# A change to a kernel

A Trainium2 kernel in Tile for eight cores. Each change is traced through the code before it is run; then its result is given, and at the end why.

## The inputs

From the reference program:

~~~python
D_MODEL = 1024
BATCH = 1
SEQ = 1024
DEPTH = 2
CTX_LEN = 256
GRID_W = 64
HGRN_HEADS = 8
HGRN_HEAD_DIM = D_MODEL // HGRN_HEADS
CHUNK = 64
CONV_WIDTH = 3
FFN_HIDDEN = ((8 * D_MODEL + 3 * 256 - 1) // (3 * 256)) * 256
N_HGRN_LAYERS = (DEPTH + 1) // 2
N_CONV_LAYERS = DEPTH // 2
N_MOD = 6
EPS = 1e-6
F_FLOOR = 1e-6
kernel_name = "hybrid_hgrn2_shortconv_dit_trunk"
_drawn_inputs = setup_float32
def setup_float32(seed: int = 0) -> dict:
    key = jax.random.key(0)
    ks = jax.random.split(key, 16)
    d = D_MODEL
    def nrm(k, shape, scale):
        return scale * jax.random.normal(k, shape, jnp.float32)
    return {
        "x": nrm(ks[0], (BATCH, SEQ, d), 1.0),
        "c": nrm(ks[1], (BATCH, d), 1.0),
        "ctx": nrm(ks[2], (BATCH, CTX_LEN, d), 1.0),
        "c_ctx": nrm(ks[3], (d,), 1.0),
        "ada_w": nrm(ks[4], (DEPTH, d, N_MOD * d), 0.5 * d ** -0.5),
        "ada_b": nrm(ks[5], (DEPTH, N_MOD * d), 0.01),
        "norm_w": 1.0 + nrm(ks[6], (DEPTH, 4, d), 0.05),
        "hgrn_w_in": nrm(ks[7], (N_HGRN_LAYERS, d, 5 * d), d ** -0.5),
        "hgrn_w_out": nrm(ks[8], (N_HGRN_LAYERS, d, d), d ** -0.5),
        "hgrn_gnorm": 1.0 + nrm(ks[9], (N_HGRN_LAYERS, HGRN_HEAD_DIM), 0.05),
        "hgrn_lb": 1.0 + nrm(ks[10], (N_HGRN_LAYERS, HGRN_HEADS * HGRN_HEAD_DIM), 0.5),
        "conv_w_in": nrm(ks[11], (N_CONV_LAYERS, d, 3 * d), d ** -0.5),
        "conv_w": nrm(ks[12], (N_CONV_LAYERS, CONV_WIDTH, d), CONV_WIDTH ** -0.5),
        "conv_w_out": nrm(ks[13], (N_CONV_LAYERS, d, d), d ** -0.5),
        "ffn_w_in": nrm(ks[14], (DEPTH, d, 2 * FFN_HIDDEN), d ** -0.5),
        "ffn_w_out": nrm(ks[15], (DEPTH, FFN_HIDDEN, d), FFN_HIDDEN ** -0.5),
    }
def setup_float32(seed=0):
    import zlib
    import numpy as np
    out = dict(_drawn_inputs(seed))
    spreads = {}
    factors = {'ctx': 37.297, 'c_ctx': 26.881, 'hgrn_gnorm': 8.731}
    for name, (base, spread) in spreads.items():
        noise = np.random.default_rng([zlib.crc32(name.encode()), seed]).standard_normal(out[name].shape)
        drawn = base * np.exp(spread * noise) if base else spread * noise
        out[name] = __import__('jax').numpy.asarray(drawn.astype(out[name].dtype))
    for name, factor in factors.items():
        out[name] = (out[name] * factor).astype(out[name].dtype)
    return out
def setup_inputs():
    return {k: jnp.asarray(v).astype(jnp.bfloat16) for k, v in setup_float32(0).items()}
~~~

## The kernel

This version passes the check below. Parts that the changes do not touch are left out, as marked.

~~~python
import numpy as np
import ml_dtypes
# ... lines 3 to 8 stand in the diff
F32 = mybir.dt.float32
BF = mybir.dt.bfloat16
I32 = mybir.dt.int32
U8 = mybir.dt.uint8
ALL = [list(range(8))]
PSUM = bass.MemoryType.PSUM
EPS = 1e-6
def input_shard_spec():
    return {
        "ffn_w_out": (None, "hbm", None),
        "conv_w_out": (None, "hbm", None),
        "conv_w": (None, None, "hbm"),
# ... lines 21 to 34 stand in the diff
    par = pid % 2
    V, ACT, PE, PL = nc.vector, nc.scalar, nc.tensor, nc.gpsimd
    pc = tc.alloc_tile_pool(name="pc", bufs=1)
    pH = tc.alloc_tile_pool(name="pH", bufs=1, side="right")
    pA = tc.alloc_tile_pool(name="pA", bufs=1, side="right")
    a2a = pc.tile([128, 8, 128], BF, name="a2a")
    G1 = pc.tile([128, 8, 2, 2], F32, name="G1")
    G2 = pc.tile([128, 8, 10], F32, name="G2")
# ... lines 43 to 52 stand in the diff
    V.memset(ones[:], 1.0)
    with tc.collective(replica_groups=ALL, shared_outs=shared, sems=30) as cc:
        semi = iter(range(30))
        def p2p(dst, src, acq):
            s = cc.sems[next(semi)]
            for arm in tc.SwitchCoreId([mybir.EngineType.Pool], n=128):
# ... lines 59 to 61 left out
                cc.remote_dma(dst, src, remote_sem=s, pid=peer.pnc, routing_id=peer.rid, dma_engine_mask=m)
            cc.wait_inc(s, 16, acquire=[acq])
        def newton(pool, ss, shape, n, tag):
            m = pool.tile(shape, F32, name=tag + "m", tag=tag + "m")
            V.tensor_scalar(m[:], ss, 1.0 / n, EPS, A.mult, A.add)
            t = pool.tile(shape, F32, name=tag + "t", tag=tag + "t")
            y = pool.tile(shape, F32, name=tag + "y", tag=tag + "y")
            V.tensor_scalar(y[:].bitcast(I32), m[:].bitcast(I32), -0.5, 0x5f3759df, A.mult, A.add)
            for _ in range(2):
                V.scalar_tensor_tensor(t[:], y[:], -0.5, y[:], A.mult, A.mult)
                V.tensor_tensor(t[:], t[:], m[:], A.mult)
                V.scalar_tensor_tensor(y[:], t[:], 1.5, y[:], A.add, A.mult)
            return y
        ps = tc.alloc_tile_pool(name="ps1", bufs=1, space=PSUM)
        def mmt():
            return ps.tile([128, 512], F32, name="mm", tag="mm", bufs=3)
        def sct(n=64):
            return ps.tile([128, 8, n], F32, name="sc", tag="sc", bufs=2)
        def tpt():
# ... lines 81 to 89 stand in the diff
            issued.append(i)
        pdma = nc.gpsimd.dma_start
        sdma = nc.sync.dma_start
        cr = pA.tile([16, 128], BF, name="cr")
        sdma(cr[0:8, :], ins["c"][0].rearrange("(j p) -> j p", p=128))
# ... lines 95 to 106 stand in the diff
        pdma(abr[:], ins["ada_b"].rearrange("l (j p) -> (l j) p", p=128))
        W = [pA.tile([128, 8, 128], BF, name=f"W{t}") for t in range(5)]
        win = ins["hgrn_w_in"][0].rearrange("(j p) f -> p j f", p=128)
        for t in (2, 0, 3):
            dma(W[t][:], win[:, :, bass.ds(t * 1024 + pid * 128, 128)])
        cvr = pA.tile([13, 128], BF, name="cvr")
        pdma(cvr[0:12, :], ins["conv_w"][0].rearrange("w (j p) -> (w j) p", p=128))
# ... lines 114 to 133 stand in the diff
            for j in range(4):
                for g in range(2):
                    dma(t[:, j, g, :], w[:, 4 * q + j, bass.ds(par * 1408 + g * 2816, 1408)])
            return t
        def ffn_out_load(l, pool, tag):
            t = pool.tile([128, 11, 1024], BF, name=f"fo{l}", tag=tag)
            w = ins["ffn_w_out"][l].rearrange("(j p) f -> p j f", p=128)
# ... lines 141 to 153 stand in the diff
                PE.matmul(mp[:, blk * 2:blk * 2 + 2], ada0[:, j, blk * 128:(blk + 1) * 128], scT[:, :, j],
                          start=(j == 0), stop=(j == 7))
        m1 = pA.tile([128, 2, 2], F32, name="m1")
        V.tensor_copy(m1[:].rearrange("p a b -> p (a b)"), mp[:, 0:4])
# ... lines 158 to 169 stand in the diff
        cn = pA.tile([32, 1024], BF, name="cn")
        V.tensor_scalar(cn[:], cown[:], r[0:32, 1:2], None, A.mult)
# ... lines 172 to 177 stand in the diff
        ab = cst[:, 64:160]
        mod1 = pH.tile([128, 2, 16], F32, name="mod1")
# ... lines 180 to 218 stand in the diff
        cols = [(0, 256), (256, 768), (768, 1280)]
        def gate_evac(p, d, n):
            lo, hi = cols[n]
# ... lines 222 to 273 stand in the diff
                for q in range(4):
                    o = c * 128 + q * 32
                    ov, rv = t[q * 32:(q + 1) * 32, c, :], rhs[:, o:o + 32]
                    if view is not None:
# ... lines 278 to 342 stand in the diff
            ACT.activation(KT[d][:, 0:2, :].rearrange("p a b -> p (a b)"), tp[:, 0:256], AF.Copy)
# ... lines 344 to 371 stand in the diff
                        ab[:, 16:48].rearrange("p (r k) -> p r k", r=8), A.add)
        V.tensor_tensor(mL1[:].rearrange("p a b -> p (a b)").rearrange("p (r k) -> p r k", r=8), G2[:, :, 4:10],
                        ab[:, 48:96].rearrange("p (r k) -> p r k", r=8), A.add)
# ... lines 375 to 379 left out
        for k, (g, n1, n2, sc, sh) in enumerate(spec):
            gw = pc.tile([128, 8], F32, name=f"gw{k}")
            V.tensor_tensor(gw[:], g, n1, A.mult)
            av = None
            if n2 is not None:
# ... lines 385 to 446 stand in the diff
        ps = tc.alloc_tile_pool(name="ps2", bufs=1, space=PSUM)
        cwin = pD.tile([128, 8, 3, 512], BF, name="cwin")
        cw = ins["conv_w_in"][0].rearrange("(j p) f -> p j f", p=128)
# ... lines 450 to 460 stand in the diff
            return pD.tile([128, 8, 64], dt, name=name, tag=name, bufs=2)
        def bc(v):
            return v.unsqueeze(2).to_broadcast([128, 8, 64])
        def rms(srcs, tag):
            sq = act_t("sq", BF)
            st = ps.tile([128, 64], F32, name="st", tag="st", bufs=2)
# ... lines 467 to 472 left out
        def chain(h, stage, ys):
            gw, av, sh = seq[stage]
            xr = xres[:, :, h * 64:(h + 1) * 64]
            yg = act_t("yg")
            E = V if stage == 0 else PL
            for k in range(2):
                E.tensor_tensor(yg[:, 4 * k:4 * k + 4], ys[k], gw[:, 4 * k:4 * k + 4].unsqueeze(2).to_broadcast([128, 4, 64]), A.mult)
# ... lines 480 to 499 stand in the diff
            hc = hcs[stage][h]
            V.tensor_tensor(hc[:, 0], t[:], bc(sh), A.add)
            p2p(hc[:, 1], hc[:, 0], hc[:, 1])
        def outproj(h, stage, wo_t, at, n):
            yp = ypt()
            ysum = act_t("ysum")
            for k in range(2):
                for j in range(4):
                    for i in range(n):
                        jo = 4 * k + j
# ... lines 510 to 518 left out
        def ffn(h, stage, win_t, wo_t):
            hc = hcs[stage][h]
            at = pD.tile([128, 11, 128], BF, name="at", tag="at", bufs=2)
            for i in range(11):
                p = ps.tile([128, 2, 128], F32, name="f1", tag="f1", bufs=2)
                for g in range(2):
# ... lines 525 to 531 stand in the diff
        us = []
        for k in range(2):
            u = pD.tile([128, 2, 66], F32, name=f"u{k}")
            V.memset(u[:], 0.0)
# ... lines 536 to 542 stand in the diff
                    for j in range(8):
                        PE.matmul(p[:, g], cwin[:, j, g, i * 128:(i + 1) * 128],
                                  hc[:, :, j, :], start=(j == 0), stop=(j == 7))
                cs = pD.tile([128, 2, 64], F32, name="cs", tag="cs", bufs=2)
# ... lines 547 to 549 left out
                t = pD.tile([128, 2, 64], F32, name="ctmp", tag="ctmp", bufs=2)
                ACT.activation(t[:], u[:, :, 0:64], AF.Copy, scale=cvw[:, 0, i:i + 1])
                V.scalar_tensor_tensor(t[:], u[:, :, 1:65], cvw[:, 1, i:i + 1], t[:], A.mult, A.add)
                V.scalar_tensor_tensor(t[:], u[:, :, 2:66], cvw[:, 2, i:i + 1], t[:], A.mult, A.add)
# ... lines 554 to 565 stand in the diff
                    ys = ffn(h, 0, f0in, f0out)
                elif stage == 2:
                    ys = conv(h, 1)
                else:
                    if h == 0:
                        f1in.append(fin_load(1, 1, pc, "fA0"))
                        f1out = ffn_out_load(1, pc, "fA1")
                    ys = ffn(h, 2, f1in, f1out)
                chain(h, stage, ys)
# ... lines 575 to 579 stand in the diff
~~~

## The check

Each version is built for the chip and then run in the instruction-level simulator with its race detector on. The run must end, and the outputs must be finite and agree with the reference within bounds. A version can fail by a data race, a semaphore race, a deadlock, NaN or inf, wrong values, a read of memory that it has not written, or a refusal by the build. The simulator fills memory that was never written with NaN and refuses most reads of bytes that still belong to an earlier tile. Tile gives a tile its slot at its first write; tiles of one tag take their slots in the order in which the code first writes them, while other ready work may be reordered; a deadlock over slots is found when the kernel is built. The race detector takes semaphore waits and drains, with what follows from them, as order. Queue order serves between TensorE's matmuls and transposes, except in the row-tile case below; on another engine it does not order a compute instruction's write after an earlier compute instruction's read, whatever the distance. It also counts as data races, when nothing orders them, two engines on one PSUM bank and 32-partition quadrant, reads included; two matmuls from different row tiles of one tiling mode into one bank and quadrant; and two Pool instructions in which different Q7 cores both read or both write the same 16 partitions, the cores being counted from each operand's start partition. A wait on an engine's compute instruction covers its earlier compute instructions. Most reads of SBUF or PSUM bytes last written under another tensor's name are refused, padding included.

## Change 1, to the kernel above

~~~diff
--- before.py
+++ after.py
@@ -3,6 +3,7 @@
 import concourse.bass as bass
 import concourse.tile as tile
 from concourse import mybir
+from concourse.masks import make_identity
 from concourse.libnrt import PhysicalAddress, get_dma_mask_from_physical
 A = mybir.AluOpType
 AF = mybir.ActivationFunctionType
@@ -21,14 +22,12 @@
     }
 def kernel(tc, ins, outs):
     nc = tc.nc
-    ident_np = np.eye(128, dtype=ml_dtypes.bfloat16)
     ii, tt = np.arange(128)[:, None] % 32, np.arange(256)[None, :] % 32
     mask_np = np.zeros((128, 5, 256), np.uint8)
     for l in range(5):
         b = 1 << l
         mask_np[:, l, :] = (ii // (2 * b) == tt // (2 * b)) & (ii // b != tt // b)
     dmask_np = (ii == tt).astype(ml_dtypes.bfloat16)
-    ident_d = nc.inline_tensor(ident_np, "ident_c")
     mask_d = nc.inline_tensor(mask_np, "mask_c")
     dmask_d = nc.inline_tensor(dmask_np, "dmask_c")
     pid = nc.sync.partition_id()
@@ -43,10 +42,11 @@
     hcs = [[pc.tile([128, 2, 8, 64], BF, name=f"hc{s}{h}") for h in range(2)] for s in range(3)]
     yrs = [[[pc.tile([128, 4, 64], BF, name=f"yr{s}{h}{k}") for k in range(2)] for h in range(2)] for s in range(3)]
     hx = [pA.tile([128, 8, 4, 160], BF, name=f"hx{k}") for k in range(2)]
-    pdr = tc.alloc_tile_pool(name="pdr", bufs=1, space=bass.MemoryType.DRAM)
-    fin = [pdr.tile([64, 8, 1024], BF, name=f"fin{h}") for h in range(2)]
-    shared = [a2a[:], G1[:], G2[:], hx[0][:], hx[1][:]] + [t[:, 1] for p in hcs for t in p] + [t[:] for p in yrs for q in p for t in q] + [t[:] for t in fin]
+    wf = pc.tile([128, 8, 1024], BF, name="wf")
+    barG = pc.tile([128, 8, 1], F32, name="barG")
+    shared = [a2a[:], G1[:], G2[:], hx[0][:], hx[1][:]] + [t[:, 1] for p in hcs for t in p] + [t[:] for p in yrs for q in p for t in q] + [wf[:], barG[:]]
     ident = pc.tile([128, 128], BF, name="ident")
+    make_identity(nc, ident[:])
     mask = pH.tile([128, 5, 256], U8, name="mask")
     dmask = pH.tile([128, 256], BF, name="dmask")
     ones = pc.tile([128, 128], BF, name="ones")
@@ -81,9 +81,16 @@
             return ps.tile([128, 1024], BF, name="tp", tag="tp", bufs=3)
         DEPTH = 3
         issued = []
+        hold = []
+        ET = mybir.EngineType
+        ms = tc.manual_schedule(engines={ET.PE, ET.Activation, ET.DVE, ET.Pool})
+        ms.__enter__()
         def dma(out, in_):
             i = nc.sync.dma_start(out, in_)
             i = getattr(i, "ins", i)
+            if hold:
+                tc.add_manual_dep(i, hold.pop().name, mybir.DependencyInfo(
+                    mybir.DependencyClass.Sync, mybir.DependencyReason.DATA), reason="after the gather is ready")
             if len(issued) >= DEPTH:
                 tc.add_manual_dep(i, issued[-DEPTH].name, mybir.DependencyInfo(
                     mybir.DependencyClass.Sync, mybir.DependencyReason.DATA), reason="pace")
@@ -95,12 +102,11 @@
         sdma(cr[8:16, :], ins["c_ctx"][:].rearrange("(j p) -> j p", p=128))
         xown = pH.tile([128, 1024], BF, name="xown")
         sdma(xown[:], ins["x"][0, bass.ds(pid * 128, 128), :])
+        cown = pA.tile([32, 1024], BF, name="cown")
+        sdma(cown[:], ins["ctx"][0, bass.ds(pid * 32, 32), :])
         ada0 = pA.tile([128, 8, 256], BF, name="ada0")
         adaw = [ins["ada_w"][l].rearrange("(j p) f -> p j f", p=128) for l in range(2)]
         sdma(ada0[:], adaw[0][:, :, bass.ds(pid * 256, 256)])
-        cown = pA.tile([32, 1024], BF, name="cown")
-        sdma(cown[:], ins["ctx"][0, bass.ds(pid * 32, 32), :])
-        pdma(ident[:], ident_d[:, :])
         nwr = pA.tile([64, 128], BF, name="nwr")
         pdma(nwr[:], ins["norm_w"].rearrange("l n (j p) -> (l n j) p", p=128))
         abr = pA.tile([96, 128], BF, name="abr")
@@ -114,20 +120,6 @@
         pdma(cvr[12:13, :], ins["hgrn_gnorm"][:, :])
         pdma(mask[:], mask_d[:, :, :])
         pdma(dmask[:], dmask_d[:, :])
-        for t in (1, 4):
-            dma(W[t][:], win[:, :, bass.ds(t * 1024 + pid * 128, 128)])
-        adc = []
-        for q in range(5):
-            t = pA.tile([128, 8, 256], BF, name=f"adc{q}", tag="adc", bufs=2)
-            if q < 2:
-                dma(t[:], adaw[0][:, :, bass.ds(pid * 512 + 2048 + 256 * q, 256)])
-            else:
-                dma(t[:], adaw[1][:, :, bass.ds(pid * 768 + 256 * (q - 2), 256)])
-            adc.append(t)
-        wout = pc.tile([128, 8, 1024], BF, name="wout", tag="wout")
-        wo_d = ins["hgrn_w_out"][0].rearrange("(j p) f -> p j f", p=128)
-        for q in range(4):
-            dma(wout[:, 2 * q:2 * q + 2, :], wo_d[:, 2 * q:2 * q + 2, :])
         def fin_load(l, q, pool, tag):
             t = pool.tile([128, 4, 2, 1408], BF, name=f"fi{l}{q}", tag=tag)
             w = ins["ffn_w_in"][l].rearrange("(j p) f -> p j f", p=128)
@@ -141,13 +133,18 @@
             for k in range(0, 11, 2):
                 dma(t[:, k:min(11, k + 2), :], w[:, k:min(11, k + 2), :])
             return t
-        f0in = [fin_load(0, q, pc, f"fA{q}") for q in range(2)]
         tp = tpt()
         PE.transpose(tp[:, 0:16], cr[:, :], ident[0:16, 0:16])
         csig = pA.tile([128, 16], F32, name="csig")
         ACT.activation(csig[:], tp[:, 0:16], AF.Sigmoid)
         scT = pA.tile([128, 2, 8], BF, name="scT")
         V.tensor_tensor(scT[:].rearrange("p a b -> p (a b)"), tp[:, 0:16], csig[:], A.mult)
+        ssx = pA.tile([128, 2], F32, name="ssx")
+        V.memset(ssx[:], 1.0)
+        junk = pA.tile([128, 1024], BF, name="junk")
+        junk2 = pA.tile([32, 1024], BF, name="junk2")
+        ACT.activation(junk[:], xown[:], AF.Square, accum_out=ssx[:, 0:1])
+        V.scalar_tensor_tensor(junk2[:], cown[:], 1.0, cown[:], A.mult, A.mult, accum_out=ssx[0:32, 1:2])
         mp = mmt()
         for blk in range(2):
             for j in range(8):
@@ -158,12 +155,6 @@
         s = cc.sems[next(semi)]
         inc = cc.remote_dma_broadcast_einops(G1[:], m1[:], remote_sem=s, repeat="R p a b -> S p R a b")
         cc.wait_inc(s, inc, acquire=[G1[:]])
-        ssx = pA.tile([128, 2], F32, name="ssx")
-        V.memset(ssx[:], 1.0)
-        junk = pA.tile([128, 1024], BF, name="junk")
-        junk2 = pA.tile([32, 1024], BF, name="junk2")
-        ACT.activation(junk[:], xown[:], AF.Square, accum_out=ssx[:, 0:1])
-        V.scalar_tensor_tensor(junk2[:], cown[:], 1.0, cown[:], A.mult, A.mult, accum_out=ssx[0:32, 1:2])
         r = newton(pA, ssx[:], [128, 2], 1024.0, "nx")
         xn = pA.tile([128, 1024], BF, name="xn")
         V.tensor_scalar(xn[:], xown[:], r[:, 0:1], None, A.mult)
@@ -172,6 +163,12 @@
         tp = tpt()
         PE.transpose(tp[:, 0:64], nwr[:, :], ident[0:64, 0:64])
         PE.transpose(tp[:, 64:160], abr[:, :], ident[0:96, 0:96])
+        tx = tpt()
+        tcx = tpt()
+        for j in range(8):
+            PE.transpose(tx[:, j * 128:(j + 1) * 128], xn[:, j * 128:(j + 1) * 128], ident[:])
+        for j in range(8):
+            PE.transpose(tcx[:, j * 32:(j + 1) * 32], cn[:, j * 128:(j + 1) * 128], ident[0:32, 0:32])
         cst = pc.tile([128, 160], F32, name="cst")
         V.tensor_copy(cst[:], tp[:, 0:160])
         nw = cst[:, 0:64].rearrange("p (l n j) -> p l n j", l=2, n=4)
@@ -180,39 +177,49 @@
         aS = pH.tile([128, 2, 8], F32, name="aS")
         for c in range(2):
             V.tensor_tensor(mod1[:, c, :], G1[:].rearrange("p r a b -> p (r a) b")[:, :, c], ab[:, 0:16], A.add)
+        for c in range(2):
             V.scalar_tensor_tensor(aS[:, c, :], mod1[:, c, 8:16], 1.0, nw[:, 0, 0, :], A.add, A.mult)
         ho = [pA.tile([128, 4, 160], BF, name=f"ho{k}") for k in range(2)]
-        tx = tpt()
-        tcx = tpt()
-        for j in range(8):
-            PE.transpose(tx[:, j * 128:(j + 1) * 128], xn[:, j * 128:(j + 1) * 128], ident[:])
-            PE.transpose(tcx[:, j * 32:(j + 1) * 32], cn[:, j * 128:(j + 1) * 128], ident[0:32, 0:32])
         for k in range(2):
             for j4 in range(4):
                 j = 4 * k + j4
-                V.tensor_scalar(ho[k][:, j4, 32:160], tx[:, j * 128:(j + 1) * 128], aS[:, 0, j:j + 1], mod1[:, 0, j:j + 1],
-                                A.mult, A.add)
+                last = V.tensor_scalar(ho[k][:, j4, 32:160], tx[:, j * 128:(j + 1) * 128], aS[:, 0, j:j + 1],
+                                       mod1[:, 0, j:j + 1], A.mult, A.add)
                 ACT.activation(ho[k][:, j4, 0:32], tcx[:, j * 32:(j + 1) * 32], AF.Identity, bias=mod1[:, 1, j:j + 1],
                                scale=aS[:, 1, j:j + 1])
             s = cc.sems[next(semi)]
             inc = cc.remote_dma_broadcast_einops(hx[k][:], ho[k][:], remote_sem=s, repeat="R p a b -> S p R a b")
             cc.wait_inc(s, inc, acquire=[hx[k][:]])
-        hcx = pA.tile([128, 8, 256], BF, name="hcx")
-        for k in range(2):
-            PL.tensor_copy(hcx[:, 4 * k:4 * k + 4, :].rearrange("p j (r t) -> p j r t", r=8),
-                           hx[k][:, :, :, 0:32].rearrange("p r j t -> p j r t"))
+        hold.append(getattr(last, "ins", last))
+        for t in (1, 4):
+            dma(W[t][:], win[:, :, bass.ds(t * 1024 + pid * 128, 128)])
+        adc = []
+        for q in range(5):
+            t = pA.tile([128, 8, 256], BF, name=f"adc{q}", tag="adc", bufs=2)
+            if q < 2:
+                dma(t[:], adaw[0][:, :, bass.ds(pid * 512 + 2048 + 256 * q, 256)])
+            else:
+                dma(t[:], adaw[1][:, :, bass.ds(pid * 768 + 256 * (q - 2), 256)])
+            adc.append(t)
+        wout = wf
+        wo_d = ins["hgrn_w_out"][0].rearrange("(j p) f -> p j f", p=128)
+        for q in range(4):
+            dma(wout[:, 2 * q:2 * q + 2, :], wo_d[:, 2 * q:2 * q + 2, :])
+        f0in = [fin_load(0, q, pc, f"fA{q}") for q in range(2)]
         F = [pH.tile([128, 1280], F32, name=f"F{d}") for d in range(2)]
         K = [pH.tile([128, 1280], BF, name=f"K{d}") for d in range(2)]
         Q = [pH.tile([128, 1024], BF, name=f"Q{d}") for d in range(2)]
         q0 = pH.tile([128, 1024], BF, name="q0")
         vt = pH.tile([128, 10, 128], BF, name="vt")
         gs = pH.tile([128, 8, 128], BF, name="gs")
+        hcx = pA.tile([128, 8, 256], BF, name="hcx")
+        for k in range(2):
+            PL.tensor_copy(hcx[:, 4 * k:4 * k + 4, :].rearrange("p j (r t) -> p j r t", r=8),
+                           hx[k][:, :, :, 0:32].rearrange("p r j t -> p j r t"))
         def tok(j, n):
-            h = hx[j // 4]
-            return h[:, :, j % 4, 0:32] if n == 0 else h[:, 4 * n - 4:4 * n, j % 4, 32:160]
+            return hcx[:, j, :] if n == 0 else hx[j // 4][:, 4 * n - 4:4 * n, j % 4, 32:160]
         def tchunk(j, i):
-            h = hx[j // 4]
-            return hcx[:, j, i * 128:(i + 1) * 128] if i < 2 else h[:, i - 2, j % 4, 32:160]
+            return hcx[:, j, i * 128:(i + 1) * 128] if i < 2 else hx[j // 4][:, i - 2, j % 4, 32:160]
         def proj_mm(p, t, n, j0, j1):
             for j in range(j0, j1):
                 PE.matmul(p[:, 0:256] if n == 0 else p[:], W[t][:, j, :], tok(j, n), start=(j == 0), stop=(j == 7))
@@ -222,52 +229,18 @@
             ACT.activation(F[d][:, lo:hi], p[:, 0:hi - lo], AF.Sigmoid)
             ACT.activation(K[d][:, lo:hi], p[:, 0:hi - lo], AF.Sigmoid, scale=-1.0)
             V.tensor_scalar(F[d][:, lo:hi], F[d][:, lo:hi], 1e-6, None, A.max)
-        pz = [mmt() for _ in range(3)]
-        pq = [sct()[:].rearrange("p a b -> p (a b)") for _ in range(2)]
-        zo = (1, 2, 0)
-        for j0 in (0, 4):
-            for n in zo[:2]:
-                proj_mm(pz[n], 2, n, j0, j0 + 4)
-            for n in range(2):
-                proj_mm(pq[n], 0, n + 1, j0, j0 + 4)
-            proj_mm(pz[0], 2, 0, j0, j0 + 4)
-        for n in zo[:2]:
-            gate_evac(pz[n], 0, n)
-        for n in range(2):
-            ACT.activation(q0[:, 512 * n:512 * n + 512], pq[n], AF.Copy, scale=128.0 ** -0.5)
-        gate_evac(pz[0], 0, 0)
-        for n in zo:
-            p = mmt()
-            proj_mm(p, 3, n, 0, 8)
-            gate_evac(p, 1, n)
-        def filler_v():
-            for i0 in (0, 4, 8):
-                n = min(4, 10 - i0)
-                p = mmt()
-                for i in range(n):
-                    for j in range(8):
-                        PE.matmul(p[:, i * 128:(i + 1) * 128], tchunk(j, i0 + i), W[1][:, j, :],
-                                  start=(j == 0), stop=(j == 7))
-                ACT.activation(vt[:, i0:i0 + n, :].rearrange("p a b -> p (a b)"), p[:, 0:n * 128], AF.Copy)
-                yield
-        def filler_g():
-            for i0 in (0, 4):
-                p = mmt()
-                for i in range(4):
-                    for j in range(8):
-                        PE.matmul(p[:, i * 128:(i + 1) * 128], tchunk(j, 2 + i0 + i), W[4][:, j, :],
-                                  start=(j == 0), stop=(j == 7))
-                sg = pA.tile([128, 512], BF, name="sgq", tag="sgq", bufs=2)
-                ACT.activation(sg[:], p[:], AF.Sigmoid)
-                V.tensor_tensor(gs[:, i0:i0 + 4, :].rearrange("p a b -> p (a b)"), p[:], sg[:], A.mult)
-                yield
-        def fillers():
-            yield from filler_v()
-            yield from filler_g()
-        fill = fillers()
+        def qmul(d, n):
+            V.tensor_tensor(Q[d][:, 512 * n:512 * n + 512], q0[:, 512 * n:512 * n + 512],
+                            F[d][:, 256 + 512 * n:768 + 512 * n], A.mult)
         P = pH.tile([128, 8, 128], BF, name="P")
         Pc = pH.tile([128, 256], BF, name="Pc")
         Pd = pH.tile([128, 256], BF, name="Pd")
+        T = [F[d][:, 256:] for d in range(2)]
+        RC = [pH.tile([128, 256], F32, name=f"RC{d}") for d in range(2)]
+        one1 = pH.tile([128, 1], F32, name="one1")
+        V.memset(one1[:], 1.0)
+        KT = [pH.tile([128, 10, 128], BF, name=f"KT{d}") for d in range(2)]
+        S0 = [pH.tile([128, 128], F32, name=f"S0{d}") for d in range(2)]
         def blocks(lhs, rhs, view=None):
             t = sct(32)
             for c in range(8):
@@ -278,65 +251,56 @@
                         ov, rv = view(ov), view(rv)
                     PE.matmul(ov, lhs[:, 256 + o:256 + o + 32], rv, start=True, stop=True)
             return t[:].rearrange("p a b -> p (a b)")
-        for d in range(2):
-            V.tensor_tensor(Q[d][:], q0[:], F[d][:, 256:], A.mult)
+        def diag(d):
             t = blocks(K[d], q0)
             if d == 0:
                 ACT.activation(Pc[:], t, AF.Copy)
             else:
                 V.tensor_tensor(Pd[:], t, dmask[:], A.mult)
-        T = [F[d][:, 256:] for d in range(2)]
-        RC = [pH.tile([128, 256], F32, name=f"RC{d}") for d in range(2)]
-        one1 = pH.tile([128, 1], F32, name="one1")
-        V.memset(one1[:], 1.0)
-        KT = [pH.tile([128, 10, 128], BF, name=f"KT{d}") for d in range(2)]
-        S0 = [None, None]
-        for l in range(7):
+        def level(d, l):
             b = 1 << l
-            Tn = []
-            for d in range(2):
-                def vw(a, k=1 - d, b=b):
-                    return a.rearrange("p (n two b) -> p n two b", two=2, b=b)[:, :, k, :]
-                if l < 5:
-                    t = blocks(K[d], Q[d], vw)
-                    V.copy_predicated(vw(Pc[:]), vw(mask[:, l, :]), vw(t))
-                elif l == 5:
-                    t = sct(32)
-                    for c in range(8):
-                        for q in (d, d + 2):
-                            o = c * 128 + q * 32
-                            o2 = c * 128 + (q ^ 1) * 32
-                            PE.matmul(t[q * 32:(q + 1) * 32, c, :], K[d][:, 256 + o:256 + o + 32], Q[d][:, o2:o2 + 32],
-                                      start=True, stop=True)
+            def vw(a, k=1 - d):
+                return a.rearrange("p (n two b) -> p n two b", two=2, b=b)[:, :, k, :]
+            if l < 5:
+                t = blocks(K[d], Q[d], vw)
+            elif l == 5:
+                t = sct(32)
+                for c in range(8):
                     for q in (d, d + 2):
-                        ACT.activation(P[q * 32:(q + 1) * 32, :, (q ^ 1) * 32:(q ^ 1) * 32 + 32],
-                                       t[q * 32:(q + 1) * 32, :, :], AF.Copy)
-                else:
-                    t = sct(64)
-                    for c in range(8):
-                        o, o2 = c * 128 + d * 64, c * 128 + (1 - d) * 64
-                        PE.matmul(t[d * 64:(d + 1) * 64, c, :], K[d][:, 256 + o:256 + o + 64], Q[d][:, o2:o2 + 64],
+                        o = c * 128 + q * 32
+                        o2 = c * 128 + (q ^ 1) * 32
+                        PE.matmul(t[q * 32:(q + 1) * 32, c, :], K[d][:, 256 + o:256 + o + 32], Q[d][:, o2:o2 + 32],
                                   start=True, stop=True)
-                    ACT.activation(P[d * 64:(d + 1) * 64, :, (1 - d) * 64:(1 - d) * 64 + 64], t[d * 64:(d + 1) * 64, :, :], AF.Copy)
-                n = 1024 // (2 * b)
-                tv = T[d].rearrange("p (n two) -> p n two", two=2)
-                qv, kv = vw(Q[d][:]), vw(K[d][:, 256:], d)
-                V.tensor_tensor(qv, qv, tv[:, :, d:d + 1].to_broadcast([128, n, b]), A.mult)
-                PL.tensor_tensor(kv, kv, tv[:, :, 1 - d:2 - d].to_broadcast([128, n, b]), A.mult)
-                tn = pH.tile([128, n], F32, name=f"T{l}{d}")
-                V.tensor_tensor(tn[:], tv[:, :, 0], tv[:, :, 1], A.mult)
-                Tn.append(tn[:])
-            T = Tn
-            next(fill, None)
-            if l in (1, 2):
-                d = l - 1
-                if d == 0:
-                    V.tensor_tensor_scan(RC[0][:, ::-1], F[0][:, 255::-1], one1[:].to_broadcast([128, 256]), 1.0, A.mult, A.mult)
-                    V.tensor_tensor(K[0][:, 0:255], K[0][:, 0:255], RC[0][:, 1:256], A.mult)
-                else:
-                    V.tensor_tensor_scan(RC[1][:], F[1][:, 0:256], one1[:].to_broadcast([128, 256]), 1.0, A.mult, A.mult)
-                    V.tensor_tensor(K[1][:, 1:256], K[1][:, 1:256], RC[1][:, 0:255], A.mult)
-        for d in range(2):
+            else:
+                t = sct(64)
+                for c in range(8):
+                    o, o2 = c * 128 + d * 64, c * 128 + (1 - d) * 64
+                    PE.matmul(t[d * 64:(d + 1) * 64, c, :], K[d][:, 256 + o:256 + o + 64], Q[d][:, o2:o2 + 64],
+                              start=True, stop=True)
+            n = 1024 // (2 * b)
+            tv = T[d].rearrange("p (n two) -> p n two", two=2)
+            qv, kv = vw(Q[d][:]), vw(K[d][:, 256:], d)
+            V.tensor_tensor(qv, qv, tv[:, :, d:d + 1].to_broadcast([128, n, b]), A.mult)
+            PL.tensor_tensor(kv, kv, tv[:, :, 1 - d:2 - d].to_broadcast([128, n, b]), A.mult)
+            tn = pH.tile([128, n], F32, name=f"T{l}{d}")
+            V.tensor_tensor(tn[:], tv[:, :, 0], tv[:, :, 1], A.mult)
+            T[d] = tn[:]
+            if l < 5:
+                V.copy_predicated(vw(Pc[:]), vw(mask[:, l, :]), vw(t))
+            elif l == 5:
+                for q in (d, d + 2):
+                    ACT.activation(P[q * 32:(q + 1) * 32, :, (q ^ 1) * 32:(q ^ 1) * 32 + 32],
+                                   t[q * 32:(q + 1) * 32, :, :], AF.Copy)
+            else:
+                ACT.activation(P[d * 64:(d + 1) * 64, :, (1 - d) * 64:(1 - d) * 64 + 64], t[d * 64:(d + 1) * 64, :, :], AF.Copy)
+        def ctx_scan(d):
+            if d == 0:
+                V.tensor_tensor_scan(RC[0][:, ::-1], F[0][:, 255::-1], one1[:].to_broadcast([128, 256]), 1.0, A.mult, A.mult)
+                V.tensor_tensor(K[0][:, 0:255], K[0][:, 0:255], RC[0][:, 1:256], A.mult)
+            else:
+                V.tensor_tensor_scan(RC[1][:], F[1][:, 0:256], one1[:].to_broadcast([128, 256]), 1.0, A.mult, A.mult)
+                V.tensor_tensor(K[1][:, 1:256], K[1][:, 1:256], RC[1][:, 0:255], A.mult)
+        def ctx_state(d):
             tp = tpt()
             for i in range(2):
                 PE.transpose(tp[:, i * 128:(i + 1) * 128], K[d][:, i * 128:(i + 1) * 128], ident[:])
@@ -344,28 +308,193 @@
             p = mmt()
             for i in range(2):
                 PE.matmul(p[:, 0:128], KT[d][:, i, :], vt[:, i, :], start=(i == 0), stop=(i == 1))
-            S0[d] = pH.tile([128, 128], F32, name=f"S0{d}")
             ACT.activation(S0[d][:], p[:, 0:128], AF.Copy)
+        m2 = pH.tile([128, 10], F32, name="m2")
+        xres = pc.tile([128, 8, 128], F32, name="xres")
+        cst2 = pc.tile([128, 13], F32, name="cst2")
+        def fillers():
+            for i0 in (0, 4, 8):
+                n = min(4, 10 - i0)
+                p = mmt()
+                for i in range(n):
+                    for j in range(8):
+                        PE.matmul(p[:, i * 128:(i + 1) * 128], tchunk(j, i0 + i), W[1][:, j, :],
+                                  start=(j == 0), stop=(j == 7))
+                    if i == n - 1:
+                        ACT.activation(vt[:, i0:i0 + n, :].rearrange("p a b -> p (a b)"), p[:, 0:n * 128], AF.Copy)
+                    yield
+            for i0 in (0, 4):
+                p = mmt()
+                for i in range(4):
+                    for j in range(8):
+                        PE.matmul(p[:, i * 128:(i + 1) * 128], tchunk(j, 2 + i0 + i), W[4][:, j, :],
+                                  start=(j == 0), stop=(j == 7))
+                    if i == 3:
+                        sg = pA.tile([128, 512], BF, name="sgq", tag="sgq", bufs=2)
+                        ACT.activation(sg[:], p[:], AF.Sigmoid)
+                        V.tensor_tensor(gs[:, i0:i0 + 4, :].rearrange("p a b -> p (a b)"), p[:], sg[:], A.mult)
+                    yield
+            mp = mmt()
+            for blk in range(10):
+                for j in range(8):
+                    w = adc[blk // 2][:, j, (blk % 2) * 128:(blk % 2) * 128 + 128]
+                    PE.matmul(mp[:, blk:blk + 1], w, scT[:, 0, j:j + 1], start=(j == 0), stop=(j == 7))
+                if blk % 2:
+                    if blk == 9:
+                        ACT.activation(m2[:], mp[:, 0:10], AF.Copy)
+                    yield
+            tp = tpt()
+            for j in range(8):
+                PE.transpose(tp[:, j * 128:(j + 1) * 128], xown[:, j * 128:(j + 1) * 128], ident[:])
+            ACT.activation(xres[:].rearrange("p a b -> p (a b)"), tp[:], AF.Copy)
+            yield
+            tp = tpt()
+            PE.transpose(tp[:, 0:13], cvr[:, :], ident[0:13, 0:13])
+            ACT.activation(cst2[:], tp[:, 0:13], AF.Copy)
+            yield
+        fillg = fillers()
+        def fill(n):
+            for _ in range(n):
+                next(fillg, None)
+        pz = [mmt() for _ in range(3)]
+        pq = [sct()[:].rearrange("p a b -> p (a b)") for _ in range(2)]
+        for n in (1, 2):
+            proj_mm(pz[n], 2, n, 0, 4)
+        for n in range(2):
+            proj_mm(pq[n], 0, n + 1, 0, 4)
+        proj_mm(pz[1], 2, 1, 4, 8)
+        gate_evac(pz[1], 0, 1)
+        proj_mm(pq[0], 0, 1, 4, 8)
+        ACT.activation(q0[:, 0:512], pq[0], AF.Copy, scale=128.0 ** -0.5)
+        qmul(0, 0)
+        proj_mm(pz[2], 2, 2, 4, 8)
+        gate_evac(pz[2], 0, 2)
+        proj_mm(pq[1], 0, 2, 4, 8)
+        ACT.activation(q0[:, 512:1024], pq[1], AF.Copy, scale=128.0 ** -0.5)
+        qmul(0, 1)
+        pb = mmt()
+        proj_mm(pb, 3, 1, 0, 8)
+        gate_evac(pb, 1, 1)
+        diag(0)
+        qmul(1, 0)
+        pb = mmt()
+        proj_mm(pb, 3, 2, 0, 8)
+        gate_evac(pb, 1, 2)
+        level(0, 0)
+        qmul(1, 1)
+        proj_mm(pz[0], 2, 0, 0, 8)
+        gate_evac(pz[0], 0, 0)
+        diag(1)
+        fill(1)
+        level(0, 1)
+        pb = mmt()
+        proj_mm(pb, 3, 0, 0, 8)
+        gate_evac(pb, 1, 0)
+        fill(1)
+        level(1, 0)
+        fill(2)
+        level(0, 2)
+        fill(2)
+        level(1, 1)
+        fill(2)
+        level(0, 3)
+        fill(2)
+        level(1, 2)
+        ctx_scan(0)
+        fill(2)
+        level(0, 4)
+        fill(2)
+        level(1, 3)
+        ctx_scan(1)
+        fill(2)
+        level(0, 5)
+        fill(2)
+        level(1, 4)
+        fill(2)
         V.tensor_tensor(Pc[:], Pc[:], Pd[:], A.add)
+        level(0, 6)
+        fill(2)
+        ctx_state(0)
+        level(1, 5)
+        fill(2)
+        ctx_state(1)
         Pcv = Pc[:].rearrange("p (a b) -> p a b", a=8)
         for q in range(4):
-            PL.tensor_copy(P[q * 32:(q + 1) * 32, :, q * 32:(q + 1) * 32], Pcv[q * 32:(q + 1) * 32])
-        tp = tpt()
-        PE.transpose(tp[:, 0:13], cvr[:, :], ident[0:13, 0:13])
-        cst2 = pc.tile([128, 13], F32, name="cst2")
-        V.tensor_copy(cst2[:], tp[:, 0:13])
-        cvw = cst2[:, 0:12].rearrange("p (w j) -> p w j", w=3)
-        gn = cst2[:, 12:13]
-        mp = mmt()
-        for blk in range(10):
-            for j in range(8):
-                w = adc[blk // 2][:, j, (blk % 2) * 128:(blk % 2) * 128 + 128]
-                PE.matmul(mp[:, blk:blk + 1], w, scT[:, 0, j:j + 1], start=(j == 0), stop=(j == 7))
-        m2 = pH.tile([128, 10], F32, name="m2")
-        V.tensor_copy(m2[:], mp[:, 0:10])
+            ACT.activation(P[q * 32:(q + 1) * 32, :, q * 32:(q + 1) * 32], Pcv[q * 32:(q + 1) * 32], AF.Copy)
+        fill(20)
+        level(1, 6)
         s = cc.sems[next(semi)]
         inc = cc.remote_dma_broadcast_einops(G2[:], m2[:], remote_sem=s, repeat="R p a -> S p R a")
         cc.wait_inc(s, inc, acquire=[G2[:]])
+        pA.release()
+        pB = tc.alloc_tile_pool(name="pB", bufs=1, reuse_waits="tile")
+        f0out = ffn_out_load(0, pB, "f0out")
+        dS = []
+        for d in range(2):
+            tp = tpt()
+            for i in range(8):
+                PE.transpose(tp[:, i * 128:(i + 1) * 128], K[d][:, 256 + i * 128:256 + (i + 1) * 128], ident[:])
+            fl = KT[d][:, 2:10, :].rearrange("p a b -> p (a b)")
+            ACT.activation(fl[:, 0:512], tp[:, 0:512], AF.Copy)
+            V.tensor_copy(fl[:, 512:1024], tp[:, 512:1024])
+            orders = list(range(7)) if d == 0 else list(range(7, 0, -1))
+            two = [mmt(), mmt()] if d == 0 else [sct()[:].rearrange("p a b -> p (a b)") for _ in range(2)]
+            dS.append({})
+            for k, c in enumerate(orders):
+                o = two[k // 4][:, (k % 4) * 128:(k % 4) * 128 + 128]
+                PE.matmul(o, KT[d][:, c + 2, :], vt[:, c + 2, :], start=True, stop=True)
+                dS[d][c] = o
+        Sb = [[None] * 8, [None] * 8]
+        S = [S0[0], S0[1]]
+        for k in range(8):
+            for d in range(2):
+                c = k if d == 0 else 7 - k
+                sb = pH.tile([128, 128], BF, name=f"Sb{d}{c}")
+                if d == 0:
+                    PL.tensor_copy(sb[:], S[d][:])
+                else:
+                    ACT.activation(sb[:], S[d][:], AF.Copy)
+                Sb[d][c] = sb
+                if k < 7:
+                    Sn = pH.tile([128, 128], F32, name=f"S{d}", tag=f"S{d}", bufs=3)
+                    V.scalar_tensor_tensor(Sn[:], S[d][:], T[d][:, c:c + 1], dS[d][c], A.mult, A.add)
+                    S[d] = Sn
+        cvw = cst2[:, 0:12].rearrange("p (w j) -> p w j", w=3)
+        gn = cst2[:, 12:13]
+        sso = pH.tile([128, 8], F32, name="sso")
+        junk3 = pH.tile([128, 128], BF, name="junk3")
+        og1 = pH.tile([128, 8, 128], BF, name="og1")
+        og = pH.tile([128, 8, 128], BF, name="og")
+        ogT = pH.tile([128, 8, 128], BF, name="ogT")
+        ops = [tpt()[:].bitcast(F32) for _ in range(2)]
+        grps = ((2, 3, 4, 5), (0, 1, 6, 7))
+        for gi, grp in enumerate(grps):
+            for k, c in enumerate(grp):
+                o = ops[gi][:, k * 128:(k + 1) * 128]
+                PE.matmul(o, P[:, c, :], vt[:, c + 2, :], start=True, stop=False)
+                PE.matmul(o, Q[0][:, c * 128:(c + 1) * 128], Sb[0][c][:], start=False, stop=False)
+                PE.matmul(o, Q[1][:, c * 128:(c + 1) * 128], Sb[1][c][:], start=False, stop=True)
+        for gi, grp in enumerate(grps):
+            for k, c in enumerate(grp):
+                ACT.activation(junk3[:], ops[gi][:, k * 128:(k + 1) * 128], AF.Square, accum_out=sso[:, c:c + 1])
+            ov = ops[gi].rearrange("p (a b) -> p a b", a=4)
+            if gi == 0:
+                V.tensor_tensor(og1[:, 2:6, :], ov, gs[:, 2:6, :], A.mult)
+            else:
+                V.tensor_tensor(og1[:, 0:2, :], ov[:, 0:2, :], gs[:, 0:2, :], A.mult)
+                V.tensor_tensor(og1[:, 6:8, :], ov[:, 2:4, :], gs[:, 6:8, :], A.mult)
+        ro = newton(pH, sso[:], [128, 8], 128.0, "no")
+        tpo = tpt()
+        for c in range(8):
+            V.tensor_scalar(og[:, c, :], og1[:, c, :], ro[:, c:c + 1], None, A.mult)
+            PE.transpose(tpo[:, c * 128:(c + 1) * 128], og[:, c, :], ident[:])
+        fl = ogT[:].rearrange("p a b -> p (a b)")
+        ACT.activation(fl[:, 0:512], tpo[:, 0:512], AF.Copy, scale=gn)
+        V.tensor_scalar(fl[:, 512:1024], tpo[:, 512:1024], gn, None, A.mult)
+        s = cc.sems[next(semi)]
+        inc = cc.remote_dma_broadcast_einops(a2a[:], ogT[:], remote_sem=s, rearrange="R p S f -> S p R f")
+        cc.wait_inc(s, inc, acquire=[a2a[:]])
+        ms.__exit__(None, None, None)
         mL0 = pc.tile([128, 4, 8], F32, name="mL0")
         mL1 = pc.tile([128, 6, 8], F32, name="mL1")
         V.tensor_tensor(mL0[:].rearrange("p a b -> p (a b)").rearrange("p (r k) -> p r k", r=8), G2[:, :, 0:4],
@@ -385,62 +514,6 @@
                 av = pc.tile([128, 8], F32, name=f"av{k}")
                 V.scalar_tensor_tensor(av[:], sc, 1.0, n2, A.add, A.mult)
             seq.append((gw, av, sh))
-        xres = pc.tile([128, 8, 128], F32, name="xres")
-        tp = tpt()
-        for j in range(8):
-            PE.transpose(tp[:, j * 128:(j + 1) * 128], xown[:, j * 128:(j + 1) * 128], ident[:])
-        ACT.activation(xres[:].rearrange("p a b -> p (a b)"), tp[:], AF.Copy)
-        pA.release()
-        pB = tc.alloc_tile_pool(name="pB", bufs=1, reuse_waits="tile")
-        f0out = ffn_out_load(0, pB, "f0out")
-        Sb = [[None] * 8, [None] * 8]
-        orders = (list(range(8)), list(range(7, -1, -1)))
-        dSs = []
-        for d in range(2):
-            tp = tpt()
-            for i in range(8):
-                PE.transpose(tp[:, i * 128:(i + 1) * 128], K[d][:, 256 + i * 128:256 + (i + 1) * 128], ident[:])
-            ACT.activation(KT[d][:, 2:10, :].rearrange("p a b -> p (a b)"), tp[:], AF.Copy)
-        S = [S0[0], S0[1]]
-        for k in range(8):
-            for d in range(2):
-                c = orders[d][k]
-                sb = pH.tile([128, 128], BF, name=f"Sb{d}{c}")
-                PL.tensor_copy(sb[:], S[d][:])
-                Sb[d][c] = sb
-                if k < 7:
-                    if k % 4 == 0:
-                        dSs = (dSs + [None, None])[-2:] if d == 0 else dSs
-                        dSs[d] = mmt()
-                    dS = dSs[d][:, (k % 4) * 128:(k % 4) * 128 + 128]
-                    PE.matmul(dS, KT[d][:, c + 2, :], vt[:, c + 2, :], start=True, stop=True)
-                    Sn = pH.tile([128, 128], F32, name=f"S{d}", tag=f"S{d}", bufs=2)
-                    V.scalar_tensor_tensor(Sn[:], S[d][:], T[d][:, c:c + 1], dS, A.mult, A.add)
-                    S[d] = Sn
-        sso = pH.tile([128, 8], F32, name="sso")
-        junk3 = pH.tile([128, 128], BF, name="junk3")
-        og = pH.tile([128, 8, 128], BF, name="og")
-        tpo = None
-        ogT = pH.tile([128, 8, 128], BF, name="ogT")
-        tpo = tpt()
-        for gi, grp in enumerate(((3, 4, 2, 5), (1, 6, 0, 7))):
-            op = ps.tile([128, 512], F32, name="o", tag="tp", bufs=3)
-            for k, c in enumerate(grp):
-                o = op[:, k * 128:(k + 1) * 128]
-                PE.matmul(o, P[:, c, :], vt[:, c + 2, :], start=True, stop=False)
-                PE.matmul(o, Q[0][:, c * 128:(c + 1) * 128], Sb[0][c][:], start=False, stop=False)
-                PE.matmul(o, Q[1][:, c * 128:(c + 1) * 128], Sb[1][c][:], start=False, stop=True)
-                ACT.activation(junk3[:], o, AF.Square, accum_out=sso[:, 4 * gi + k:4 * gi + k + 1])
-            ro = newton(pH, sso[:, 4 * gi:4 * gi + 4], [128, 4], 128.0, f"no{gi}")
-            for k, c in enumerate(grp):
-                o = op[:, k * 128:(k + 1) * 128]
-                V.scalar_tensor_tensor(og[:, c, :], o, ro[:, k:k + 1], gs[:, c, :], A.mult, A.mult)
-            for k, c in enumerate(grp):
-                PE.transpose(tpo[:, c * 128:(c + 1) * 128], og[:, c, :], ident[:])
-        ACT.activation(ogT[:].rearrange("p a b -> p (a b)"), tpo[:], AF.Copy, scale=gn)
-        s = cc.sems[next(semi)]
-        inc = cc.remote_dma_broadcast_einops(a2a[:], ogT[:], remote_sem=s, rearrange="R p S f -> S p R f")
-        cc.wait_inc(s, inc, acquire=[a2a[:]])
         ps.release()
         pH.release()
         pD = tc.alloc_tile_pool(name="pD", bufs=1, side="right", reuse_waits="tile")
@@ -450,11 +523,12 @@
         for g in range(3):
             for q in range(2):
                 dma(cwin[:, 4 * q:4 * q + 4, g, :], cw[:, 4 * q:4 * q + 4, bass.ds(g * 1024 + par * 512, 512)])
-        cwo = pc.tile([128, 4, 1024], BF, name="cwo", tag="wout")
+        cwo = pD.tile([128, 4, 1024], BF, name="cwo")
         cwo_d = ins["conv_w_out"][0].rearrange("(j p) f -> p j f", p=128)
         for q in range(2):
             dma(cwo[:, 2 * q:2 * q + 2, :], cwo_d[:, 2 * q:2 * q + 2, :])
-        f1in = [fin_load(1, 0, pD, "f1in0")]
+        f1in = [fin_load(1, 0, pB, "f1in0")]
+        xf = pD.tile([128, 1024], BF, name="xf")
         def ypt():
             return [ps.tile([128, 4, 2, 64], F32, name="y", tag="y", bufs=4) for _ in range(2)]
         def act_t(name, dt=F32):
@@ -480,20 +554,21 @@
             r = rms(ys, f"na{h}")
             V.tensor_tensor(yg[:], yg[:], r[:].unsqueeze(1).to_broadcast([128, 8, 64]), A.mult)
             if stage == 3:
-                xo = act_t("xo", BF)
+                xo = act_t("xa", BF)
                 V.tensor_tensor(xo[:], xr, yg[:], A.add)
-                tp = ps.tile([64, 1024], BF, name="tpf", tag="st", bufs=2)
+                tp = ps.tile([128, 1024], BF, name="tpf", tag="st", bufs=2)
+                hp = slice(h * 64, h * 64 + 64)
                 for j in range(8):
-                    PE.transpose(tp[:, j * 128:(j + 1) * 128], xo[:, j, :], ident[:])
-                xf = pD.tile([64, 1024], BF, name=f"xf{h}")
-                ACT.activation(xf[:], tp[:], AF.Copy)
+                    PE.transpose(tp[hp, j * 128:(j + 1) * 128], xo[:, j, :], ident[:])
+                ACT.activation(xf[hp, 0:512], tp[hp, 0:512], AF.Copy)
+                V.tensor_copy(xf[hp, 512:1024], tp[hp, 512:1024])
                 s = cc.sems[next(semi)]
-                inc = cc.remote_dma_broadcast_einops(fin[h][:], xf[:], remote_sem=s, repeat="R p f -> S p R f")
-                cc.wait_inc(s, inc, acquire=[fin[h][:]])
-                dma(outs[0][0].rearrange("(r h p) f -> h p r f", h=2, p=64)[h], fin[h][:])
+                inc = cc.remote_dma_broadcast_einops(wf[hp], xf[hp], remote_sem=s, repeat="R p f -> S p R f")
+                cc.wait_inc(s, inc, acquire=[wf[hp]])
+                nc.sync.dma_start(outs[0][0].rearrange("(r h p) f -> h p r f", h=2, p=64)[h], wf[hp])
                 return
             V.tensor_tensor(xr, xr, yg[:], A.add)
-            t = act_t("xa")
+            t = act_t("xa", BF)
             PL.tensor_tensor(t[:], xr, bc(av[:]), A.mult)
             r = rms([xr], f"nb{h}")
             V.tensor_tensor(t[:], t[:], r[:].unsqueeze(1).to_broadcast([128, 8, 64]), A.mult)
@@ -525,7 +600,7 @@
                     for j in range(8):
                         PE.matmul(p[:, g, :].rearrange("p (a b) -> p a b", a=2), win_t[j // 4][:, j % 4, g, i * 128:(i + 1) * 128],
                                   hc[:, :, j, :], start=(j == 0), stop=(j == 7))
-                sg = pD.tile([128, 128], F32, name="sg", tag="sg", bufs=2)
+                sg = pD.tile([128, 128], BF, name="sg", tag="sg", bufs=2)
                 ACT.activation(sg[:], p[:, 0, :], AF.Silu)
                 V.tensor_tensor(at[:, i, :], sg[:], p[:, 1, :], A.mult)
             return outproj(h, stage, wo_t, at, 11)
@@ -536,7 +611,7 @@
             us.append(u)
         def conv(h, stage):
             hc = hcs[stage][h]
-            at = pD.tile([128, 4, 128], BF, name="ac", tag="ac", bufs=2)
+            at = pD.tile([128, 4, 128], BF, name="ac", tag="at", bufs=2)
             for i in range(4):
                 p = ps.tile([128, 3, 2, 64], F32, name="f1", tag="f1", bufs=2)
                 for g in range(3):
@@ -554,12 +629,19 @@
                 V.tensor_tensor(at[:, i, :].rearrange("p (a b) -> p a b", a=2), t[:], p[:, 0], A.mult)
             return outproj(h, stage, cwo, at, 4)
         yp = ypt()
-        for jo in range(8):
-            for h in range(8):
-                PE.matmul(yp[jo // 4][:, jo % 4].rearrange("p a b -> p (a b)"), wout[:, h, jo * 128:(jo + 1) * 128], a2a[:, h, :],
-                          start=(h == 0), stop=(h == 7))
         for h in range(2):
-            chain(h, 0, [yp[0][:, :, h, :], yp[1][:, :, h, :]])
+            for jo in range(8):
+                for e in range(8):
+                    PE.matmul(yp[jo // 4][:, jo % 4, h], wout[:, e, jo * 128:(jo + 1) * 128], a2a[:, e, h * 64:h * 64 + 64],
+                              start=(e == 0), stop=(e == 7))
+        bar = pD.tile([128, 1], F32, name="bar")
+        with tc.manual_schedule(engines={ET.DVE, ET.Activation}):
+            chain(0, 0, [yp[0][:, :, 0, :], yp[1][:, :, 0, :]])
+            ACT.activation(bar[:], yp[1][:, 3, 1, 63:64], AF.Copy)
+            chain(1, 0, [yp[0][:, :, 1, :], yp[1][:, :, 1, :]])
+        s = cc.sems[next(semi)]
+        inc = cc.remote_dma_broadcast_einops(barG[:], bar[:], remote_sem=s, repeat="R p a -> S p R a")
+        cc.wait_inc(s, inc, acquire=[barG[:], wf[:]])
         for stage in range(1, 4):
             for h in range(2):
                 if stage == 1:
@@ -575,5 +657,4 @@
         ps.release()
         pD.release()
         pB.release()
-    pdr.release()
     pc.release()
~~~

### Trace

1. Hunks in order.
- `make_identity` replaces the `ident_d` DMA.
- DRAM `fin` is dropped. `wf` (16 KiB) and `barG` enter pool `pc` and the `shared` list.
- `manual_schedule` covers PE, ACT, DVE and Pool. `hold` adds one dependency to a DMA.
- Loads of `W[1]`, `W[4]`, `adc`, `wout` and `f0in` come later, and `wout = wf`.
- `ssx`, `tx` and `tcx` move earlier.
- The gate, level and filler phase becomes an explicit interleaving over tags `mm`, `sc` and `tp`.
- `pA.release()` and `pB` come earlier. The state products `dS` use two `mm` and two `sc` tiles. `S{d}` gets `bufs=3`, and `og1` is new.
- `cwo` goes to `pD`, `f1in0` to `pB`, and `xf` becomes one 128-partition tile.
- `sg` and `xa` become BF, and tag `ac` becomes `at`.
- Stage 0 output is made per half, and a `bar` broadcast precedes reuse of `wf`.

2. Identity. `make_identity(nc, ident[:])` writes all 128 columns before the first `PE.transpose(... ident[0:16, 0:16])`, under the same name. Tile orders the RAW. Closed.

3. `hold`. The first held DMA is `W[1]`; it waits for `last`, the final `ho` write on DVE. That write needs `G1`, `tx` and `aS`, whose loads (`cr`, `ada0`, `xown`, `cown`, `nwr`, `abr`) are coded earlier. `W[2]`, `W[0]` and `W[3]` are also earlier. No cycle is visible.

4. `mm` slots (3). First writes run `mp`, `pz[1]`, `pz[2]`, `pb`(3,1), `pb`(3,2), `pz[0]`, filler 1, `pb`(3,0). `pz[0]` takes its slot only at its first write, after `pz[1]` and `pz[2]` have been evacuated. A filler holds one slot across yields, so `pb` and `ctx_state` find another. `sc` tiles are evacuated inside each `level`. Does a filler starve? The yields are 10 + 8 + 5 + 1 + 1 = 25. The fills before `ctx_state(0)` are 1 + 1 + 10×2 = 22, so `vt` (10) and `gs` (18) are complete. `fill(20)` exhausts the rest before `m2` is sent. Closed.

5. PSUM banks. `mm` 3 + `sc` 2 + `tp` 3 = 8; later `y` 4 + `f1` 2 + `st` 2 = 8. ACT and DVE both read halves of one 2 KiB `tp` bank: `fl[:, 0:512]` on ACT, `fl[:, 512:1024]` on DVE. The Trainium skill's PSUM page counts even read against read as a collision. Tile's bank tracker serializes two engines on one bank of a tensor, so this closes.

6. Level order. `level(0,0)` needs both halves of `Q[0]`: `qmul(0,0)` and `qmul(0,1)` precede it. `diag(1)` precedes `level(1,0)` and follows the `pb` evacuations for n=1 and n=2. Within a level, the K and Q updates now precede the `copy_predicated`, but the `blocks` matmuls that read the old values come earlier still. The d=0 and d=1 writes to `Pc` have different `k`, hence disjoint columns. The add of `Pd` follows `level(1,4)` and `level(0,4)`. At l=6, n = 8, so `T[d]` has eight columns, as the state chain reads. Values hold.

7. State products. For d=0, `orders` is 0..6 and the loop uses c = 0..6 for k < 7; for d=1 it is 7..1 against c = 7−k = 7..1. Every `dS[d][c]` exists. `ops` as F32 is 512 columns in one bank, and the two `ops` plus `tpo` fill the three `tp` slots. Closed.

8. `wf` reuse. May a peer write the final gather over a `wout` still being read? `bar` copies `yp[1][:, 3, 1, 63:64]`, produced by the last matmul group (h=1, jo=7). PE matmuls complete in order, so all `wout` reads are done. `cc.wait_inc(s, inc, acquire=[barG[:], wf[:]])` is ahead of the stage 3 broadcasts. The final writes use disjoint halves `hp`. Closed on the printed lines.

9. The stage 3 transpose writes `tp[hp]` at partition 64 for h=1, a legal column tile; `xf[hp]` is written fully before it is sent. Closed.

10. Space. `pc`, `pH` and `pA` are all open until `pA.release()`. Bytes per partition, small tiles padded to 32:
- `pc`: `a2a` 2048, `G1` 128, `G2` 320, `hcs` 12288, `yrs` 6144, `wf` 16384, `barG` 32, `ident` and `ones` 512, `fA0` and `fA1` 45056, `cst` 640, `xres` 4096, `cst2` 64, `mL0` and `mL1` 320, `gw` and `av` about 224. Sum 88256.
- `pH`: `mask` 1280, `dmask` 512, `xown` 2048, `mod1` and `aS` 192, `F` 10240, `K` 5120, `Q` 4096, `q0` 2048, `vt` 2560, `gs` 2048, `P` 2048, `Pc` and `Pd` 1024, `RC` 2048, `one1` 32, `KT` 5120, `S0` 1024, `T{l}{d}` 8128, `m2` 64, `Sb` 4096, `S` 3072, `sso` 32, `junk3` 256, `og1`, `og` and `ogT` 6144, newton 96. Sum 63328.
- `pA`: `hx` 20480, `cr` 256, `cown` 2048, `ada0` 4096, `nwr` and `abr` 512, `W` 10240, `cvr` 256, `adc` 8192, `csig`, `scT` and `ssx` 128, `junk` and `junk2` 4096, `m1` 32, newton 96, `xn` and `cn` 4096, `ho` 2560, `hcx` 4096, `sgq` 2048. Sum 63232.

Total 214816. The Trainium skill's SBUF page gives about 208 KiB usable, 212992 bytes: over by 1824.

11. Cross-check with the passing code. Take away `barG` 32, one `S` buffer per direction 1024 and `og1` 2048, and add 96 for the second newton set: 211808, which fits with 1184 to spare. The growth of 3008 exceeds that room. Could `og1` and the third `S` buffer reuse `pA`'s bytes, being written after its release? `pA` lies beyond `pH` on the same side, so `pH`'s full extent must sit beside a live `pA` if a pool is one contiguous region. How the builder sizes a pool is not printed, and the skill's figure is approximate.

12. Later phase: `pc` 88256 + `pB` 45056 leaves ample room for `pD`, which lost `f1in0`.

13. Weighing. Scheduling, slots, values and the `wf` barrier close. The one open fault is space: the three pools exceed the usable SBUF by 1824 bytes, met at build time before any run. The forecast is a refusal for lack of space, with real doubt about the exact limit and pool layout.

Verdict before the run: the build refuses it (chance of passing: 45 in 100).

### Result

The version was refused by the build.

~~~text
ValueError: Not enough space for pool "pA" with 61.75 kb per partition, max_allocated=0 in MemoryType.SB. There was 59.8125 kb per partition left
Pool allocated at kernel.py:46
~~~

## Trying a fix

Steps 10 and 13 found this: the 61.75 kb of `pA` are their 63232 bytes. The message leaves 59.8125 kb, so 1984 bytes are missing. `junk` is never read and dies before `xn`, of equal size, is written; one shared slot frees 2048.

~~~diff
--- before.py
+++ after.py
@@ -142,5 +142,5 @@
         ssx = pA.tile([128, 2], F32, name="ssx")
         V.memset(ssx[:], 1.0)
-        junk = pA.tile([128, 1024], BF, name="junk")
+        junk = pA.tile([128, 1024], BF, name="junk", tag="junk")
         junk2 = pA.tile([32, 1024], BF, name="junk2")
         ACT.activation(junk[:], xown[:], AF.Square, accum_out=ssx[:, 0:1])
@@ -157,5 +157,5 @@
         cc.wait_inc(s, inc, acquire=[G1[:]])
         r = newton(pA, ssx[:], [128, 2], 1024.0, "nx")
-        xn = pA.tile([128, 1024], BF, name="xn")
+        xn = pA.tile([128, 1024], BF, name="xn", tag="junk")
         V.tensor_scalar(xn[:], xown[:], r[:, 0:1], None, A.mult)
         cn = pA.tile([32, 1024], BF, name="cn")
~~~

`pA` shrinks to 59.75 kb against 59.8125 kb left, so 64 bytes remain. The `xn` write already needs `ssx`, which the Square that fills `junk` produces, so the shared slot adds no cycle; `xn` is written whole before its transposes. The later pools have ample room by the trace's sums. The main risk is a fault in the manual schedule, the slots or the `wf` reuse that the refusal hid. Chance of passing: 68 in 100.

The patched version passed the check.

The pass confirms that the cut in `pA`, with 64 bytes left, is enough, and bears out the forecast on the manual schedule, the slots and `wf`; the patched version was not run on a chip. The patch cures the fault for the check. It gives up nothing of the change: `ssx` already put the `xn` write after the Square. `cn` over `junk2` would free the same amount.

## Why change 1 failed

The bytes per partition of all pools open together must fit in SBUF. `pH` is charged at its full size beside `pA`, so tiles first written after `pA.release()` count too. The limit is met when the kernel is built. Before the change the smaller tiles left room: growth of 3008 less the shortfall implies 1024 bytes to spare (inferred from the printed tiles).

On a chip. The build refuses this version, so no program exists and nothing reaches a chip.

The trace in hindsight. The forecast of a refusal for space was right. Steps 10 and 11 decided it: the sum for `pA` and the growth of 3008 hold.

Step 10, "over by 1824", is false: the message gives 1984. Step 13's "by 1824 bytes" repeats it. Step 11's "1184 to spare" is then 1024. The missing 160 bytes may be tiles in left-out lines or a slightly different limit; no printed line says which.

The question in step 11, whether `og1` and the third `S` buffer could reuse bytes of `pA`, is answered by the room left: it agrees, but for those 160 bytes, with `pH` charged in full, so they could not.

Step 6, "different `k`, hence disjoint columns", is true only within one level: `level(0, 2)` and `level(1, 1)` share columns of `Pc`, and there the mask keeps their elements apart.

The pass of the patched version shows no second fault behind the refusal, and agrees with the closings of steps 2 to 9.

To carry over. When a change adds tiles or `bufs` to a pool, add up in bytes every pool that is open together, counting tiles first written after another pool's release. Subtract the growth from the room that the passing kernel had left.
